# A change to a kernel

A Trainium2 kernel in raw Bass. Each change is traced through the code before it is run; then its result is given, and at the end why.

## The inputs

From the reference program:

~~~python
D_MODEL = 1024
BATCH = 1
SEQ = 1024
DEPTH = 2
GRID_W = 64
CTX_LEN = 256
MLA_HEADS = 8
MLA_NOPE = 64
MLA_ROPE = 32
MLA_V = 64
MLA_QK = MLA_NOPE + MLA_ROPE
MLA_WIDTH = MLA_HEADS * MLA_V
Q_RANK = 256
KV_RANK = 128
SC_WIDTH = 256
SC_K = 3
CF_WIDTH = 256
CF_K = 31
D_MIX = MLA_WIDTH + SC_WIDTH + CF_WIDTH
IN_SPLITS = (Q_RANK, KV_RANK, MLA_ROPE, MLA_WIDTH, SC_WIDTH, SC_WIDTH, SC_WIDTH, SC_WIDTH, 2 * CF_WIDTH, CF_WIDTH)
D_IN = Q_RANK + KV_RANK + MLA_ROPE + MLA_WIDTH + 4 * SC_WIDTH + 3 * CF_WIDTH
ROPE_THETA = 10000.0
Q_BLOCK = 128
EPS = 1e-6
LN_EPS = 1e-5
DEPTH_2 = 1
N_MOD = 6
ADA_SCALE = 0.5
DN_ALPHA = (2 * DEPTH_2) ** 0.25
DN_BETA = (8 * DEPTH_2) ** -0.25
SSD_HEADS = 8
SSD_HEAD_DIM = 64
SSD_INNER = SSD_HEADS * SSD_HEAD_DIM
SSD_GROUPS = 2
SSD_STATE = 128
SSD_CONV = 3
SSD_CHUNK = 128
SSD_XBC = SSD_INNER + 2 * SSD_GROUPS * SSD_STATE
RWKV_HEADS = 4
RWKV_HEAD_DIM = 64
RWKV_WIDTH = RWKV_HEADS * RWKV_HEAD_DIM
RWKV_DECAY_LORA = 64
GLA_HEADS = 4
def setup_inputs(seed=0):
    out = dict(first_inputs(seed))
    for name, value in second_inputs(seed + 1).items():
        if name != "x":
            out[name + "_2"] = value
    return out
def setup_inputs(seed=0):
    import zlib
    import numpy as np
    out = dict(_drawn_inputs(seed))
    spreads = {}
    factors = {'ctx': 3.96,
     'q_norm_w': 8.0,
     'kv_norm_w': 6.849,
     'q_head_norm_w': 8.0,
     'k_head_norm_w': 8.0,
     'cf_conv_b': 5.34,
     'cf_ln_w': 6.617,
     'cf_ln_b': 7.927,
     'cf_pw_b': 4.92,
     'ctx_2': 5.488,
     'c_ctx_2': 6.443,
     'ssd_conv_b_2': 23.3,
     'ssd_dt_bias_2': 81.76,
     'ssd_a_log_2': 2.678,
     'ssd_d_2': 38.528,
     'ssd_norm_w_2': 13.641,
     'rwkv_w2_2': 8.0,
     'rwkv_a0_2': 8.0,
     'rwkv_a2_2': 4.832,
     'rwkv_kk_2': 25.874,
     'rwkv_ka_2': 4.675,
     'rwkv_rk_2': 4.234,
     'rwkv_lnx_w_2': 36.89,
     'rwkv_lnx_b_2': 200.0,
     'gla_gu_2': 5.805,
     'gla_gb_2': 4.408,
     'gla_norm_w_2': 29.616,
     'ln2_b_2': 2.804}
    for name, (base, spread) in spreads.items():
        noise = np.random.default_rng([zlib.crc32(name.encode()), seed]).standard_normal(out[name].shape)
        drawn = base * np.exp(spread * noise) if base else spread * noise
        out[name] = jnp.asarray(drawn.astype(out[name].dtype))
    for name, factor in factors.items():
        out[name] = (out[name] * factor).astype(out[name].dtype)
    return out
~~~

## The kernel

This version passes the check below. Parts that the changes do not touch are left out, as marked.

~~~python
from contextlib import ExitStack, nullcontext
import numpy as np
import concourse.bass as bass
from concourse import mybir
F32 = mybir.dt.float32
U32 = mybir.dt.uint32
I32 = mybir.dt.int32
ALU = mybir.AluOpType
ACT = mybir.ActivationFunctionType
AX = mybir.AxisListType
P = 128
NCTX = 256
# ... lines 13 to 21 left out
PW = 1328
# ... lines 23 to 35 left out
    parts, at, n = [], {}, 0
# ... lines 37 to 42 left out
        at[name] = (n, a.shape[1])
# ... lines 44 to 99 left out
    at, n = {}, 0
    for name, a, l in COLUMNS:
        at[name] = n
        n += int(np.prod(shapes[a] if l is None else shapes[a][1:])) // P
    return at, n
def lay_columns(inputs):
    return np.concatenate([np.asarray(inputs[a] if l is None else inputs[a][l], np.float32).reshape(-1, P).T for _, a, l in COLUMNS], 1)
# ... lines 107 to 120 left out
    def hit(self, *name):
        c = self.count
        c.n += 1
        self.mine = c.n
        if name:
            c.known[self.scope + name] = c.n
        return c.sem
# ... lines 128 to 131 left out
    def at(self, *name):
        c = self.count
        return c.sem, (1 if c.dry else c.known[self.scope + name])
    def own(self):
        return self.count.sem, self.mine or max(self.count.n, 1)
class Landing:
# ... lines 138 to 143 left out
    def hit(self, *name):
        i, r = self.n % len(self.sems), self.n // len(self.sems)
        self.n += 1
        self.known[name] = (i, 16 * (r + 1))
        return self.sems[i]
    def at(self, *name):
        i, v = (0, 16) if self.dry else self.known[name]
        return self.sems[i], v
    def landed(self):
        k = len(self.sems)
        new = {i % k: 16 * (i // k + 1) for i in range(self.told, self.n)}
        self.told = self.n
        return [(self.sems[i], v) for i, v in new.items()]
class Dry:
    def op(self, *a, **k):
        return self
    matmul = transpose = activation = tensor_copy = tensor_tensor = tensor_scalar = op
    scalar_tensor_tensor = tensor_reduce = reciprocal = memset = dma_start = op
    indirect_dma_start = then_inc = wait_ge = sem_inc = max = max_index = match_replace = op
    tensor_tensor_scan = bn_stats = bn_aggr = op
    tensor = vector = scalar = gpsimd = sync = op
    def value_load(self, *a, **k):
        return 0
    def If(self, cond):
        return nullcontext()
def weave(*lanes):
    lanes = list(lanes)
    while lanes:
        for g in list(lanes):
            if next(g, "end") == "end":
                lanes.remove(g)
def staged(*lanes):
    lanes, t = sorted(lanes, key=lambda x: x[0]), 0
    while lanes:
        for lane in list(lanes):
            if lane[0] <= t and next(lane[1], "end") == "end":
                lanes.remove(lane)
        t += 1
def steps(g):
    for _ in g:
        pass
def paced(g, counts):
    for n in counts:
        for _ in range(n):
            if next(g, "end") == "end":
                return
        yield
def build(nc, A, out):
    with ExitStack() as ctx:
        sem = lambda name: ctx.enter_context(nc.semaphore(name))
        ar = ctx.enter_context(nc.sbuf_tensor("arena", [P, ARENA], F32))
        ps = ctx.enter_context(nc.psum_tensor("banks", [P, 8 * 512], F32))
        sems = {n: sem(n) for n in ("tensor_done", "vector_done", "scalar_done", "gpsimd_done", "stage_open",
                                    "rest_tensor_done", "rest_vector_done", "rest_scalar_done", "rest_gpsimd_done")}
        for name, n in (("loaded", 40), ("stored", 24), ("rest_loaded", 12), ("rest_stored", 8)):
            sems[name] = [sem(f"{name}{i}") for i in range(n)]
        shapes = {"u1": [DIN, T], "kr_d": [T, 32], "y_d": [D, T], "z_d": [T, 512], "dt_d": [T, 16],
                  "rk_d": [T, 1024], "lo_d": [384, T], "g_d": [T, 512], "gd_d": [32, T], "og_d": [T, 256], "x_d": [D, T],
                  "q_d": [NT * QK, HN * P], "k_d": [QK, HN * T], "v_d": [T, 512],
                  "h_d": [NX + 4 * P, D], "r_d": [NX + 4 * P, D], "r1_d": [NX + 4 * P, D], "l_d": [P * 256, 2]}
        B = {n: nc.dram_tensor(n, s, F32).ap() for n, s in shapes.items()}
        B["e_d"] = nc.dram_tensor("e_d", [P, 2], I32).ap()
        known = {}
        dry = [Dry() for _ in range(5)]
        program(None, A, B, out, ar, ps, sems, known, *dry)
        program(nc, A, B, out, ar, ps, sems, known, nc.tensor, nc.vector, nc.scalar, nc.gpsimd, nc.sync)
def program(nc, A, B, out, ar, ps, sems, known, pe, dve, act, pool, sp):
    dry = nc is None
    count = lambda name: Count(sems[name], known.setdefault(name, {}), dry)
    TC, VC, SC, GC = (count(f"{n}_done") for n in ("tensor", "vector", "scalar", "gpsimd"))
    landing = lambda name: Landing(sems[name], known.setdefault(name, {}), dry)
# ... lines 215 to 227 stand in the diff
            e.wait_ge(sems["stage_open"], gates)
    def reg(o, n, p=P):
        return ar[0:p, o:o + n]
    def bank(b, n=512, p=P):
        return ps[0:p, 512 * b:512 * b + n]
    _, cat = host_constants()
    CN = A["consts"].shape[1] - A["columns"]
    CONST = ARENA - CN
    def cm(name, rows=P):
        o, n = cat[name]
        return ar[0:rows, CONST + o:CONST + o + n]
    ident, ones = cm("id"), cm("ones")
    V0 = CONST - A["columns"]
    cols = {name: V0 + o for name, o in A["column_at"].items()}
    def col(name, j=0, n=1):
        return reg(cols[name] + j, n)
    MODS = [V0 - 100, V0 - 200]
    ACOL = V0 - 264
    LIM = ACOL - 16
    SPARE = 46048
    X = reg(XR, 10240).rearrange("p (k t) -> p k t", k=KT)
    H = reg(HR, 10240).rearrange("p (k t) -> p k t", k=KT)
    class modulation:
        def __init__(self, S, wdram, bias, cn, ccn, n, wbuf, nbuf, dst, columns):
            self.a = (S, wdram, bias, cn, ccn, n, wbuf, nbuf, dst)
            self.nblk, self.nj = n // 512, n // P
            self.cs = reg(ACOL - 16, 16).rearrange("p (k c) -> p k c", c=2)
            self.row = reg(wbuf + 4096 * nbuf, 512)
            self.m = dst
            self.columns = columns
            self.groups = [(r, min(4, self.nblk - r)) for r in range(0, self.nblk, 4)]
        def slot(self, q):
            wbuf, nbuf = self.a[6:8]
            return reg(wbuf + 4096 * (q % nbuf), 4096).rearrange("p (h n) -> p h n", h=2)
        def sync(self, e):
            S, wdram, nbuf = self.a[0], self.a[1], self.a[7]
            Tn, Vn, Sn, Gn = points(S)
            q = 0
            for r, nb in self.groups:
                for k2 in range(0, KT, 2):
                    if q >= nbuf:
                        e.wait_ge(*Tn.at("mm", q - nbuf))
                    ld.turn(e)
                    e.dma_start(self.slot(q)[:, :, 0:512 * nb], wdram[P * k2:P * k2 + 256, 512 * r:512 * (r + nb)]
                                .rearrange("(h p) n -> p h n", p=P)).then_inc(ld.hit(S, "w", q), 16)
                    q += 1
                    yield
                yield
            yield
        def scalar(self, e):
            S, cn, ccn = self.a[0], self.a[3], self.a[4]
            Tn, Vn, Sn, Gn = points(S)
            e.activation(self.cs[:, :, 0], col(cn, 0, 8), ACT.Silu).then_inc(Sn.hit(), 1)
            e.activation(self.cs[:, :, 1], col(ccn, 0, 8), ACT.Silu).then_inc(Sn.hit("silu"), 1)
            for r, nb in self.groups:
                for _ in range(KT // 2 + 1):
                    yield
            yield
        def tensor(self, e):
            S = self.a[0]
            Tn, Vn, Sn, Gn = points(S)
            acc, turned = bank(6), bank(7)
            q = 0
            e.wait_ge(*Sn.at("silu"))
            for r, nb in self.groups:
# ... lines 293 to 305 left out
                for j in range(4):
                    i = e.transpose(turned[:, P * j:P * j + P], self.row[:, P * j:P * j + P], ident)
                i.then_inc(Tn.hit("turned", r), 1)
                yield
            yield
        def vector(self, e):
            S, bias = self.a[0], self.a[2]
            Tn, Vn, Sn, Gn = points(S)
            acc, turned = bank(6), bank(7)
            e.memset(self.row, 0.0).then_inc(Vn.hit(), 1)
            for gi, (r, nb) in enumerate(self.groups):
                for _ in range(KT // 2):
# ... lines 318 to 322 left out
                src = turned.rearrange("p (q b c) -> p b q c", q=4, b=4)[:, 0:nb, :, 0:2]
                e.wait_ge(*Tn.at("turned", r))
# ... lines 325 to 360 left out
    class normed:
        def __init__(self, S, src, dst, centre, eps, acol, scol, block, room, there, columns=lambda e: None, quick=False):
# ... lines 363 to 408 left out
        def vector(self, e):
            Tn, Vn, Sn, Gn = points(*self.name())
            n, rs, mean = self.n, self.room.rs[:, 0:self.n], self.room.mean
            for _ in range(2 if self.quick else 9):
# ... lines 413 to 445 left out
        def scalar(self, e):
            Tn, Vn, Sn, Gn = points(*self.name())
            rs, t0 = self.room.rs[:, 0:self.n], self.t0
            if self.centre:
                for _ in range(2 if self.quick else 9):
# ... lines 451 to 472 left out
    class tiling:
        def __init__(self, jobs):
# ... lines 475 to 492 left out
            self.stores = [n for n, t in enumerate(self.tiles) if t[1]["kind"] not in ("pad", "four")]
            self.place = {n: q for q, n in enumerate(self.stores)}
# ... lines 495 to 498 left out
    class project:
        def __init__(self, S, plan, src, norms, after, fine=None):
# ... lines 501 to 504 left out
            assert fine is None or fine % 4 == 0
        def bank(self, n):
            return bank(n % 4 if n < self.fine else n % 2)
# ... lines 508 to 549 left out
        def tensor(self, e):
# ... lines 551 to 587 left out
            assert not norms
        def scalar(self, e):
            S, plan = self.S, self.plan
            Tn, Vn, Sn, Gn = points(S)
            for n, (wi, jb, o, j, m, b) in enumerate(plan.tiles):
                f = ACT.Copy if jb["func"] is None else jb["func"]
# ... lines 594 to 614 left out
        def gpsimd(self, e, part=None):
            S, plan = self.S, self.plan
            Tn, Vn, Sn, Gn = points(S)
            for q in part or range(len(plan.stores)):
                n = plan.stores[q]
# ... lines 620 to 625 left out
    CB = 32768
# ... lines 627 to 630 left out
    class preparation:
        def __init__(self, l, last, into, final):
# ... lines 633 to 638 left out
            self.turns = {"k": table(2560), "q": table(CB + 11 * PW + 512)}
            self.krb = reg(CB + 11 * PW + 1056, 320).rearrange("p (j n) -> p j n", j=NT)
            assert CB + 11 * PW + 1056 + 320 <= LIM
# ... lines 642 to 649 left out
            assert 3136 + 3 * 2184 <= 10240
# ... lines 651 to 691 left out
        def row_sync(self, e, n):
# ... lines 693 to 708 left out
            for _ in range(3):
# ... lines 710 to 714 left out
            for _ in range(5):
# ... lines 716 to 788 left out
        def row_tensor(self, e, n):
# ... lines 790 to 804 left out
            for _ in range(4):
                yield
            e.wait_ge(*Vn.at("turned", n))
# ... lines 808 to 816 left out
        def row_scalar(self, e, n):
# ... lines 818 to 823 left out
            for g in range(2):
                e.wait_ge(*Tn.at("mm", n, g))
                src, q4 = self.mm[g].rearrange("p (h n) -> p h n", h=4), b["qt"][:, 4 * g:4 * g + 4, :]
                if kind == "q":
                    e.activation(q4, self.mm[g][:, 0:384].rearrange("p (h n) -> p h n", h=4), ACT.Copy).then_inc(Sn.hit("rows", n), 1)
                else:
                    e.activation(q4[:, :, 0:64], src[:, :, 0:64], ACT.Copy, scale=self.rkv[:, ti:ti + 1]).then_inc(Sn.hit(), 1)
                    if g == 0 and self.values_before(n) is not None:
                        e.wait_ge(*ld.at(self.S, "v", self.values_before(n)))
                    e.activation(b["v"][:, 256 * g:256 * g + 256].rearrange("p (h n) -> p h n", h=4), src[:, :, 64:128], ACT.Copy, scale=self.rkv[:, ti:ti + 1]).then_inc(Sn.hit("rows", n), 1)
# ... lines 834 to 850 left out
            for g in range(2):
                e.activation(b["out"][:, 4 * g:4 * g + 4, :], self.tr[g][0:QK, :].rearrange("p (h t) -> p h t", h=4), ACT.Copy, scale=self.scale_of[kind]).then_inc(Sn.hit("out", n), 1)
            yield
        def row_vector(self, e, n):
# ... lines 855 to 878 left out
            if ti >= 2:
# ... lines 880 to 885 left out
                e.tensor_tensor(x2, xc[:, :, 16:32], xs_[:, :, 0:16], ALU.add).then_inc(Vn.hit("turned", n), 1)
            else:
                e.wait_ge(*Vn.own())
                e.tensor_tensor(x, x, w32.unsqueeze(1).broadcast_to([P, HN, 32]), ALU.mult).then_inc(Vn.hit("turned", n), 1)
# ... lines 890 to 898 left out
    class first_into:
# ... lines 900 to 917 left out
        def jobs(self):
# ... lines 919 to 922 left out
            for ft in range(2):
                for i, nm in enumerate(("ca", "cg", "sc", "si", "sb")):
                    cbuf[nm, ft] = reg(CB + PW * (2 * i + ft), PW)
            cbuf["tmp"] = reg(CB + PW * 10, PW)
# ... lines 927 to 993 left out
        def gpsimd(self, e, *mod):
            e.wait_ge(*TC.of(mod[0]).at("mm", mod[1]))
            strips = reg(CB, 10 * PW).rearrange("p (i n) -> p i n", n=PW)
            for o, n in ((0, CO), (CO + NCTX, XO - CO - NCTX), (XO + NX, PW - XO - NX)):
# ... lines 998 to 1002 left out
            self.into.gpsimd(e, range(between, len(self.plan.stores)))
# ... lines 1004 to 1052 left out
    class conv_end:
        def __init__(self, l, last, cbuf, plan):
# ... lines 1055 to 1059 left out
            self.pw = reg(CB + 11 * PW, 512).rearrange("p (k n) -> p k n", k=2)
# ... lines 1061 to 1167 left out
    def attention(l, last):
        S = f"att{l}"
        Tn, Vn, Sn, Gn = points(S)
# ... lines 1171 to 1181 left out
        assert o <= LIM
# ... lines 1183 to 1193 left out
        def before(n, q, step=1):
# ... lines 1195 to 1226 left out
        def core_tensor(e):
# ... lines 1228 to 1237 left out
            def turned(n, q, j0, jn):
# ... lines 1239 to 1265 left out
            for n in range(N):
# ... lines 1267 to 1270 left out
                for part in parts(n):
                    turned(n, *part)
# ... lines 1273 to 1318 left out
        def core_scalar(e):
            def copied(n, q, j0, jn):
# ... lines 1321 to 1323 left out
                e.activation(ptr[n % 4][:, P * j0:P * (j0 + jn)], bank(3 + q)[:, 0:P * jn], ACT.Copy).then_inc(Sn.hit("turn", n, q), 1)
# ... lines 1325 to 1336 left out
        core_sync(sp), core_tensor(pe), core_vector(dve), core_scalar(act)
        final = parts(N - 1)[-1][0]
        class ended:
            def keys(self, e):
                e.wait_ge(*Tn.at("scores", N - 1, final))
            def turned(self, e):
# ... lines 1343 to 1348 left out
                self.all(e)
                e.wait_ge(*ld.at(S, "convolved"))
            def residual(self, e, b, k):
                if k == 0:
                    e.wait_ge(*ld.at(S, "x", b[0]))
        return ended()
    order = [list(range(NT)), [1, 0] + list(range(NT - 1, 1, -1))]
    h8 = lambda a: a.rearrange("p (h n) -> p h n", h=8)
    h4 = lambda a: a.rearrange("p (h n) -> p h n", h=4)
    v8 = lambda a: a.rearrange("p (g n) -> p g n", g=8)
    class Bump:
        def __init__(self, o):
            self.o = o
        def __call__(self, n, p=P):
            r = reg(self.o, n, p)
            self.o += n
            assert self.o <= LIM, (self.o, LIM)
            return r
    class Slots:
        def __init__(self, banks):
            self.banks, self.uses = banks, []
        def give(self, *use, but=None):
            if but is not None and self.banks[len(self.uses) % len(self.banks)] is but:
                self.uses.append(None)
            self.uses.append(use)
        def of(self, *use):
            return self.banks[self.uses.index(use) % len(self.banks)]
        def free(self, e, Vn, Sn, *use):
            q = self.uses.index(use) - len(self.banks)
            if q >= 0 and self.uses[q] is None:
                q -= len(self.banks)
            if q >= 0:
                for c in (Vn, Sn):
                    if c.has("free", *self.uses[q]):
                        e.wait_ge(*c.at("free", *self.uses[q]))
    def mixers(after):
        ssd, gla = "ssd", "gla"
        al = Bump(0)
        xs = al(5120).rearrange("p (j n) -> p j n", j=NT)
        bt = al(2560).rearrange("p (j n) -> p j n", j=NT)
        Y = al(4096).rearrange("p (j n) -> p j n", j=8)
        SS = [al(512), al(512)]
        la, dtt = al(160), al(160)
        ea, ed, et_, dte = al(320), al(320), al(160), al(320)
        dtb, alg, dsk = al(16), al(16), al(8)
        xer, yo = [al(512), al(512)], al(512)
        before = al.o
        lh, md, gm = [al(512), al(512)], [al(512) for _ in range(4)], [al(128) for _ in range(4)]
        xde = [al(512), al(512)]
        end_of = [dict(z=al(512), t=al(512), q=al(256)) for _ in range(2)]
        QK4 = al(5120).rearrange("p (j n) -> p j n", j=NT)
        og = al(2048).rearrange("p (j n) -> p j n", j=8)
        GS, GG, GSt = al(160), al(80), [al(64), al(64)]
        assert al.o <= CB
        al = Bump(before)
        gd, gu, gb_, gtmp = al(1280), al(128), [al(128), al(128)], al(2560)
        al = Bump(CB)
# ... lines 1406 to 1416 stand in the diff
        inflows = [n for n, (step, d) in enumerate(items) if step < NT - 1]
        outs = [n for n, (step, d) in enumerate(items) if order[d][step] >= 2]
        offs = [n for n in outs if items[n][0]]
        inner = [5, 6, 4, 7, 3, 8, 2, 9]
        final = [max(n for n, (step, d) in enumerate(items) if order[d][step] == ti) for ti in inner]
        masks = ((cm("le"), cm("gt"), cm("le")), (cm("ge"), cm("lt"), cm("ge")))
        def fm(i, ti):
            o = (CO if ti < 2 else XO - NCTX) + P * ti
            return xp[i][:, o:o + P]
        def hb(a, d, ti, full=True):
            o = (160 * d if full else 0) + 16 * ti + 8 * d
            return a[:, o:o + 8].unsqueeze(2).broadcast_to([P, 8, 64])
        def load_sync(e):
            def load(dst, src, *name):
                ld.turn(e)
                e.dma_start(dst, src).then_inc(ld.hit(*name), 16)
            for d in range(2):
                load(gd[32 * d:32 * d + 16, :], B["gd_d"][16 * d:16 * d + 16, :], gla, "gd", d)
                load(gu[32 * d:32 * d + 16, :], A["gla_gu_2"][0, d], gla, "gu", d)
                row_bcast(e, gb_[d], A["gla_gb_2"][0, d], gla, "gb", d)
            load(v3(dtt), B["dt_d"].rearrange("(j p) n -> p j n", p=P), ssd, "dt")
            row_bcast(e, dtb, A["ssd_dt_bias_2"][0].rearrange("a b -> (a b)"), ssd, "dtb")
            row_bcast(e, alg, A["ssd_a_log_2"][0].rearrange("a b -> (a b)"), ssd, "alg")
            row_bcast(e, dsk, A["ssd_d_2"][0], ssd, "dsk")
            load(QK4, B["g_d"].rearrange("(j p) n -> p j n", p=P), gla, "qk")
            load(og, B["og_d"][NCTX:T, :].rearrange("(j p) n -> p j n", p=P), gla, "og")
            row_bcast(e, gla_w, A["gla_norm_w_2"][0], gla, "w")
            row_bcast(e, ssd_w, A["ssd_norm_w_2"][0], ssd, "w")
            for r, ti in enumerate(inner):
                if r >= 2:
                    e.wait_ge(*GC.of("ends").at("z", r - 2))
                load(end_of[r % 2]["z"], B["z_d"][P * ti:P * ti + P, :], "ends", "z", r)
        def prepare_tensor(e):
            Tn, Vn, Sn, Gn = points("prep")
            for d in range(2):
                e.wait_ge(*ld.at(gla, "gd", d))
                e.wait_ge(*ld.at(gla, "gu", d))
                if d:
                    e.wait_ge(*Vn.at("gate", 0))
                for ti in range(NT):
                    op = e.matmul(ps[:, 2560 + 128 * ti:2560 + 128 * ti + 128], gd[32 * d:32 * d + 16, P * ti:P * ti + P], gu[32 * d:32 * d + 16, :], start=True, stop=True)
                op.then_inc(Tn.hit("gate", d), 1)
            for ti in range(NT):
                if ti >= 2:
                    e.wait_ge(*Sn.at("xs", ti - 2))
                for k in range(4):
                    op = e.transpose(bank(ti % 2)[:, P * k:P * k + P], fm(k, ti), ident)
                op.then_inc(Tn.hit("xs", ti), 1)
                if ti >= 2:
                    e.wait_ge(*Vn.at("bt", ti - 2))
                for k in range(2):
                    op = e.transpose(bank(3 + ti % 2)[:, P * k:P * k + P], fm(4 + k, ti), ident)
                op.then_inc(Tn.hit("bt", ti), 1)
            e.wait_ge(*Vn.at("la"))
            e.wait_ge(*Sn.at("xs", NT - 1))
            for d, (a, b_) in enumerate((("le", "gt"), ("ge", "lt"))):
                op = e.matmul(ps[:, 160 * d:160 * d + 160], cm(a), la, start=True, stop=True)
                op = e.matmul(ps[:, 512 + 160 * d:672 + 160 * d], cm(b_), la, start=True, stop=True)
            op = e.matmul(ps[:, 1024:1184], ones, la, start=True, stop=True)
            op.then_inc(Tn.hit("decay"), 1)
            e.wait_ge(*Vn.at("gla"))
# ... lines 1478 to 1485 left out
            e.wait_ge(*ld.at(gla, "qk"))
        def prepare_vector(e):
            Tn, Vn, Sn, Gn = points("prep")
            for d in range(2):
                e.wait_ge(*Tn.at("gate", d))
                e.wait_ge(*ld.at(gla, "gb", d))
                e.tensor_tensor(lav[:, d, :, :], ps[:, 2560:3840].rearrange("p (j n) -> p j n", j=NT), gb_[d].unsqueeze(1).broadcast_to([P, NT, P]), ALU.add).then_inc(Vn.hit("gate", d), 1)
            e.wait_ge(*Vn.own())
            e.tensor_scalar(gtmp, gla_, -1.0, None, ALU.mult).then_inc(Vn.hit(), 1)
            e.wait_ge(*Vn.own())
            e.tensor_tensor(gtmp, gtmp, gla_, ALU.min).then_inc(Vn.hit("gsoft"), 1)
            e.wait_ge(*ld.at(ssd, "dt"))
            e.wait_ge(*ld.at(ssd, "dtb"))
# ... lines 1499 to 1520 left out
            e.scalar_tensor_tensor(gla_, gla_, 0.0, gtmp, ALU.min, ALU.subtract).then_inc(Vn.hit(), 1)
            e.wait_ge(*Vn.own())
            e.tensor_scalar(gla_, gla_, 1.0 / 16.0, None, ALU.mult).then_inc(Vn.hit("gla"), 1)
# ... lines 1524 to 1542 left out
        def prepare_scalar(e):
            Tn, Vn, Sn, Gn = points("prep")
            for ti in range(2):
                e.wait_ge(*Tn.at("xs", ti))
                e.activation(xs[:, ti, :], bank(ti % 2), ACT.Copy).then_inc(Sn.hit("xs", ti), 1)
# ... lines 1548 to 1551 left out
            e.wait_ge(*ld.at(ssd, "alg"))
            e.activation(alg, alg, ACT.Exp).then_inc(Sn.hit("alg"), 1)
            for ti in range(2, NT):
                e.wait_ge(*Tn.at("xs", ti))
                e.activation(xs[:, ti, :], bank(ti % 2), ACT.Copy).then_inc(Sn.hit("xs", ti), 1)
# ... lines 1557 to 1566 left out
        def prepare_gpsimd(e):
            Tn, Vn, Sn, Gn = points("prep")
            e.wait_ge(*ld.at(ssd, "dsk"))
# ... lines 1570 to 1572 left out
            e.wait_ge(*ld.at(gla, "og"))
            e.wait_ge(*ld.at(gla, "w"))
# ... lines 1575 to 1580 left out
        class states:
            def vector(self, e):
                Tn, Vn, Sn, Gn = points(ssd)
# ... lines 1584 to 1609 left out
            def tensor(self, e):
                Tn, Vn, Sn, Gn = points(ssd)
# ... lines 1612 to 1629 left out
        class chunks32:
# ... lines 1631 to 1704 left out
                e.tensor_scalar(at(b["st"], cs[0]), GSd, GS[:, go + 4 + cs[0]:go + 5 + cs[0]], None, ALU.mult).then_inc(Vn.hit(), 1)
# ... lines 1706 to 1708 left out
                    e.scalar_tensor_tensor(dst, at(b["st"], c), GG[:, 40 * d + 4 * ti + c:40 * d + 4 * ti + c + 1], at(b["ds"], c), ALU.mult, ALU.add).then_inc(Vn.hit("state"), 1)
# ... lines 1710 to 1716 left out
            def scalar(self, e):
# ... lines 1718 to 1731 left out
                for c in range(4):
                    r = slice(32 * c, 32 * c + 32)
                    e.activation(b["kx"][r, P * c:P * c + P], b["k"][r, :], ACT.Copy).then_inc(Sn.hit("kx"), 1)
                if self.want:
# ... lines 1736 to 1738 left out
                    e.activation(b["kT"], self.A[:, 256:384], ACT.Copy).then_inc(Sn.hit(), 1)
                    for h in range(4):
                        r = slice(32 * h, 32 * h + 32)
                        e.activation(b["qx"][r, P * h:P * h + P], self.A[r, 128:256], ACT.Copy).then_inc(Sn.hit("qx"), 1)
                yield
        class inside:
# ... lines 1745 to 1806 left out
            def scalar(self, e):
                r, ti = self.r, self.ti
                Tn, Vn, Sn, Gn = points("inside", r)
                def wide(u):
# ... lines 1811 to 1815 left out
                    for h in range(4):
                        lac = 16 * ti + 8 * d + 4 * g + h
                        e.activation(lh[u % 2][:, P * h:P * h + P], masks[d][1], ACT.Copy, scale=la[:, lac:lac + 1]).then_inc(Sn.hit("lh", u), 1)
# ... lines 1819 to 1828 left out
        def gated(e, r):
            Tn, Vn, Sn, Gn = points("ends")
            ti = inner[r]
            for d in range(2):
                if VC.of(ssd).has("Y", ti, d):
                    e.wait_ge(*VC.of(ssd).at("Y", ti, d))
            e.wait_ge(*VC.of("inside", r).at("sum"))
            e.wait_ge(*ld.at("ends", "z", r))
            e.tensor_tensor(Y[:, ti - 2, :], Y[:, ti - 2, :], end_of[r % 2]["z"], ALU.mult).then_inc(Gn.hit("z", r), 1)
        def squared(e, r):
# ... lines 1839 to 1843 left out
            e.tensor_tensor(end_of[r % 2]["q"], y, y, ALU.mult).then_inc(Gn.hit("square", r), 1)
            e.wait_ge(*Gn.own())
            e.tensor_tensor(y, y, og[:, inner[r] - 2, :], ALU.mult).then_inc(Gn.hit("gla", r), 1)
        def ends_gpsimd(e):
            by = [(max(5 * r + 7, 2 * final[r] + 1), 0, r) for r in range(8)] + [(2 * final[r] + 5, 1, r) for r in range(8)]
            for _, kind, r in sorted(by):
                (gated, squared)[kind](e, r)
        def squares_scalar(e, r):
            Tn, Vn, Sn, Gn = points("ends")
            e.wait_ge(*Gn.at("z", r))
            for g in range(2):
                e.activation(end_of[r % 2]["t"][:, 256 * g:256 * g + 256], Y[:, inner[r] - 2, 256 * g:256 * g + 256], ACT.Square, scale=0.5, accum_out=S[:, 6 * r + g:6 * r + g + 1]).then_inc(Sn.hit("square", r), 1)
            yield
        def sums_vector(e, r):
            Tn, Vn, Sn, Gn = points("ends")
            e.wait_ge(*Gn.at("square", r))
            e.tensor_reduce(S[:, 6 * r + 2:6 * r + 6], h4(end_of[r % 2]["q"]), AX.X, ALU.add).then_inc(Vn.hit("sum", r), 1)
            yield
        groups = [(0, 6), (6, 8)]
        def roots_scalar(e, i):
            Tn, Vn, Sn, Gn = points("ends")
            a, b = groups[i]
            e.wait_ge(*Vn.at("var", i))
            e.activation(S[:, 6 * a:6 * b], S[:, 6 * a:6 * b], ACT.Sqrt).then_inc(Sn.hit("root", i), 1)
            yield
        def ends_vector(e):
            Tn, Vn, Sn, Gn = points("ends")
            def variances(i):
                a, b = groups[i]
                for r in range(a, b):
                    e.wait_ge(*Sn.at("square", r))
                    e.wait_ge(*Vn.at("sum", r))
                e.tensor_scalar(S[:, 6 * a:6 * b], S[:, 6 * a:6 * b], 1.0 / 64, 1e-5, ALU.mult, ALU.add).then_inc(Vn.hit("var", i), 1)
            def inverse(i):
                a, b = groups[i]
                e.wait_ge(*Sn.at("root", i))
                e.reciprocal(S[:, 6 * a:6 * b], S[:, 6 * a:6 * b]).then_inc(Vn.hit("rs", i), 1)
            def scaled(r):
                y, gy = Y[:, inner[r] - 2, :], GY[:, inner[r] - 2, :]
                e.wait_ge(*Vn.at("rs", int(r >= 6)))
                for g in range(2):
                    c = slice(256 * g, 256 * g + 256)
                    e.scalar_tensor_tensor(y[:, c], y[:, c], S[:, 6 * r + g:6 * r + g + 1], ssd_w[:, c], ALU.mult, ALU.mult).then_inc(Vn.hit("ssd", r), 1)
                e.wait_ge(*Gn.at("gla", r))
                e.tensor_tensor(h4(gy), h4(gy), S[:, 6 * r + 2:6 * r + 6].unsqueeze(2).broadcast_to([P, 4, 64]), ALU.mult).then_inc(Vn.hit("gla", r), 1)
            variances(0)
            yield
            e.wait_ge(*ld.at(ssd, "w"))
            inverse(0), scaled(0)
            yield
            for r in (1, 2, 3):
                scaled(r)
            steps(sums_vector(e, 6)), steps(sums_vector(e, 7))
            variances(1)
            scaled(4)
            inverse(1)
            for r in (5, 6, 7):
                scaled(r)
            yield
        def ends_tensor(e):
            Tn, Vn, Sn, Gn = points("ends")
            for r, ti in enumerate(inner):
                if r >= 2:
                    e.wait_ge(*Sn.at("out", r - 2))
                for name, nk, b, y in (("ssd", 4, r % 2, Y), ("gla", 2, 4 + r % 2, GY)):
                    e.wait_ge(*Vn.at(name, r))
                    for k in range(nk):
                        op = e.transpose(bank(b)[:, P * k:P * k + P], y[:, ti - 2, P * k:P * k + P], ident)
                    op.then_inc(Tn.hit(name, r), 1)
# ... lines 1913 to 1925 stand in the diff
            st.turn(e)
            e.dma_start(y_d[row0:row0 + P * nk, P * inner[r]:P * inner[r] + P].rearrange("(k p) t -> p k t", p=P),
                        buf[:, 0:P * nk].rearrange("p (k t) -> p k t", k=nk)).then_inc(st.hit(S, "y", r), 16)
        state = states()
        scans = [(2 * n, chunks32(n)) for n in range(len(items))]
        inners = [(5 * r, inside(r)) for r in range(8)]
        when = lambda r: max(5 * r + 7, 2 * final[r] + 1) + 2
        load_sync(sp)
        prepare_tensor(pe), prepare_vector(dve), prepare_scalar(act), prepare_gpsimd(pool)
        staged((0, state.tensor(pe)), *[(s, o.tensor(pe)) for s, o in scans + inners])
# ... lines 1936 to 1951 stand in the diff
        R, K, V, KK = (RK[:, :, 256 * i:256 * i + 256] for i in range(4))
        Y = al(2048).rearrange("p (j n) -> p j n", j=8)
        lo_ = [al(1280) for _ in range(3)]
        BS = al(40)
        rows = al(256 * 9)
        rb = [rows[:, 256 * i:256 * i + 256] for i in range(9)]
        w2, a2, g2 = al(256), al(256), al(256)
        mark = al.o
        mix = "rwkv"
        heads = lambda a: a.rearrange("p (g n) -> p g n", n=64)
        met = []
        for ti in (ti for step in zip(*order) for ti in step):
            if ti not in met:
                met.append(ti)
        def scan_sync(e):
            def load(dst, src, *name):
                ld.turn(e)
                e.dma_start(dst, src).then_inc(ld.hit(mix, *name), 16)
            srcs = [A["rwkv_w0_2"][0, 0], A["rwkv_a0_2"][0, 0], A["rwkv_w0_2"][0, 1], A["rwkv_a0_2"][0, 1], None, A["rwkv_ka_2"][0],
                    A["rwkv_rk_2"][0].rearrange("a b -> (a b)"), A["rwkv_lnx_w_2"][0], A["rwkv_lnx_b_2"][0]]
            parameter = lambda i: row_bcast(e, rb[i], srcs[i], mix, "row", i)
            tile = lambda ti: load(RK[:, ti, :], B["rk_d"][P * ti:P * ti + P, :], "tile", ti)
            assert all(RK.shape[2] * (ti + 1) <= 7680 for ti in met[0:3])
            for i, (nm, dst) in enumerate((("w2", w2), ("a2", a2))):
                load(lo_[i], B["lo_d"][P * i:P * i + P, :], "lo", i)
                load(dst, A[f"rwkv_{nm}_2"][0].rearrange("a k n -> (a k) n"), nm)
            parameter(0), parameter(1), parameter(5), tile(met[0])
            parameter(2), parameter(3), parameter(6), tile(met[1]), tile(met[2])
            yield
            for ti in met[3:]:
                tile(ti)
            load(lo_[2], B["lo_d"][256:384, :], "lo", 2)
            load(g2, A["rwkv_g2_2"][0], "g2")
            parameter(7), parameter(8)
        loads = scan_sync(sp)
        next(loads)
        yield
        def there(e, n, *parameters):
            for i in parameters if n < 2 else ():
                e.wait_ge(*ld.at(mix, "row", i))
            step, d = items[n]
            if next(i for i, (s_, f) in enumerate(items) if order[f][s_] == order[d][step]) == n:
                e.wait_ge(*ld.at(mix, "tile", order[d][step]))
        al.o = mark
        z3 = lambda a: a.rearrange("p (g v) -> p g v", g=2)
        h64 = lambda a: a.rearrange("p (h n) -> p h n", n=64)
        both4 = lambda nm: cm(nm).unsqueeze(1).broadcast_to([P, 4, 64])
        LEVELS = (2, 4, 8, 16, 32)
        PERIOD, LONG = 7, 18
        half = [slice(0, 64), slice(64, 128)]
        items = [(step, d) for step in range(NT) for d in range(2)]
        wanted = lambda step, d: order[d][step] >= 2
        class lane:
            def __init__(self, i):
                self.la2, self.kd, self.bb, self.acs, self.ep, self.em, self.ex = (al(n) for n in (512, 256, 256, 256, 256, 256, 256))
                self.sg, self.aa = self.la2[:, 0:256], self.la2[:, 256:512]
                self.al_, self.be, self.ka, self.rh = (al(256) for _ in range(4))
# ... lines 2009 to 2016 left out
                self.WT, self.X1, self.UB, self.q1 = (al(256) for _ in range(4))
# ... lines 2018 to 2186 left out
        def pre_scalar(e, n):
# ... lines 2188 to 2207 left out
            for q in range(2):
                w_ = 512 if want or q == 0 else 256
                e.wait_ge(*Tn.at("tr", n, q))
                e.activation(b.tr[:, 512 * q:512 * q + w_], sl.of("tr", n, q)[:, 0:w_], ACT.Copy).then_inc(Sn.hit("free", "tr", n, q), 1)
# ... lines 2212 to 2214 left out
            for li, s_ in enumerate(LEVELS):
                e.wait_ge(*Tn.at("x", n, li))
                e.activation(b.XX, sl.of("x", n, s_)[:, 0:256], ACT.Copy).then_inc(Sn.hit("free", "x", n, s_), 1)
                yield
                if s_ == 2:
                    e.wait_ge(*Tn.at("x1", n))
                    e.activation(b.X1, sl.of("x1", n)[:, 0:256], ACT.Copy).then_inc(Sn.hit("free", "x1", n), 1)
                yield
            e.wait_ge(*Tn.at("ub", n))
            for c, tp in enumerate(half):
                e.activation(b.WTv[:, :, tp], sl.of("wt", n, c)[:, 0:P].rearrange("p (g t) -> p g t", g=2), ACT.Copy, scale=-1.0).then_inc(Sn.hit("turned", n, c), 1)
            for c, tp in enumerate(half):
                e.activation(b.UB[tp, :], sl.of("wt", n, c)[tp, 256:512], ACT.Copy, scale=-1.0).then_inc(Sn.hit("free", "wt", n, c), 1)
# ... lines 2228 to 2269 left out
        def chain_tensor(e, n):
# ... lines 2271 to 2275 left out
            for ci, c in enumerate(s.chunks):
                tp = half[c]
                e.wait_ge(*Sn.at("turned", n, 1))
# ... lines 2279 to 2356 left out
        steps(loads)
# ... lines 2358 to 2362 left out
        gate()
        al.o = mark
        t1, t2, sq = ([al(1024), al(1024)] for _ in range(3))
# ... lines 2366 to 2374 left out
        def end_vector(e):
# ... lines 2376 to 2383 left out
            for i in range(2):
# ... lines 2385 to 2400 left out
                e.wait_ge(*Tn.at("gate", i))
                e.wait_ge(*Vn.own())
                e.tensor_tensor(t1[i], t1[i], gates[i], ALU.mult).then_inc(Vn.hit("y", i), 1)
        def end_scalar(e):
# ... lines 2405 to 2411 left out
            for i in range(2):
                for k in range(2):
                    e.wait_ge(*Tn.at("out", i, k))
                    e.activation(ybuf[i][:, 512 * k:512 * k + 512], columns[i][:, 512 * k:512 * k + 512], ACT.Copy).then_inc(Sn.hit("out", i, k), 1)
        def end_tensor(e):
            Tn, Vn, Sn, Gn = points(end)
            for i in range(2):
# ... lines 2419 to 2421 left out
                op.then_inc(Tn.hit("gate", i), 1)
# ... lines 2423 to 2436 left out
        gate()
    ALPHA = 2.0 ** 0.25
    XB = TB3[1:]
    def moe_sparse(m2):
# ... lines 2441 to 2446 left out
        al = Bump(6144 * SLOTS)
# ... lines 2448 to 2452 left out
        al = Bump(20480)
        rwt = al(512).rearrange("p (k n) -> p k n", k=KT)
        rbr = al(64)
        SC_, SELS, MR, MK, CW, DST = (al(512) for _ in range(6))
# ... lines 2457 to 2476 left out
        assert al.o <= 6144 * SLOTS
# ... lines 2478 to 2480 left out
        ssg, shd, shT = ([sh(256), sh(256)] for _ in range(3))
# ... lines 2482 to 2488 left out
        def route_sync(e):
# ... lines 2490 to 2500 left out
            for q in range(9):
                if q < 8:
                    e.wait_ge(*SC.of("shared").at("turned", turn_at["H", q]))
# ... lines 2504 to 2517 left out
        def route_tensor(e):
# ... lines 2519 to 2529 left out
            for _ in range(2):
# ... lines 2531 to 2549 left out
            steps(shared)
        def route_scalar(e):
# ... lines 2552 to 2555 left out
            steps(shared_scalar(e))
        def route_vector(e):
# ... lines 2558 to 2704 left out
            steps(shared)
# ... lines 2706 to 2725 left out
        def shared_tensor(e):
            Tn, Vn, Sn, Gn = points("shared")
            def turn_rows(kind, ti):
                n = turn_at[kind, ti]
                if n:
                    e.wait_ge(*Sn.at("turned", n - 1))
# ... lines 2732 to 2735 left out
                op.then_inc(Tn.hit("turned", n), 1)
# ... lines 2737 to 2766 left out
        def shared_scalar(e):
            Tn, Vn, Sn, Gn = points("shared")
            def rows_out(kind, ti):
                n = turn_at[kind, ti]
                e.wait_ge(*Tn.at("turned", n))
# ... lines 2772 to 2775 left out
                e.activation((stg if kind == "H" else xst)[ti % 2], both, ACT.Copy, scale=1.0 if kind == "H" else ALPHA).then_inc(Sn.hit("turned", n), 1)
            for q in range(9):
# ... lines 2778 to 2783 left out
                if q:
# ... lines 2785 to 2788 left out
                    e.activation(shT[p % 2], HBK[:, 0:256], ACT.Copy).then_inc(Sn.hit("hT", p), 1)
                    rows_out("X", p)
                yield
        def shared_vector(e):
            Tn, Vn, Sn, Gn = points("shared")
            for q in range(9):
# ... lines 2795 to 2799 left out
                if q:
# ... lines 2801 to 2806 left out
                    e.wait_ge(*Sn.at("turned", turn_at["X", p]))
# ... lines 2808 to 2810 left out
        route_sync(sp), route_tensor(pe), route_vector(dve), route_scalar(act), route_gpsimd(pool)
        gate()
        al = Bump(mark)
        xg = [al(1024) for _ in range(3)]
        xT = [al(1024) for _ in range(2)]
        sgr = [al(256) for _ in range(2)]
        hd = [al(256) for _ in range(2)]
        hT = [al(256) for _ in range(2)]
        og = [al(1024) for _ in range(3)]
        ABK = [bank(0), bank(1)]
        XBK = ps[:, 1024:2048]
        class blocks:
            def __init__(self, S, q0, turns, word, counts, ld, st):
# ... lines 2824 to 2826 left out
                whose = [i for i, n in enumerate(turns) for _ in range(n)]
# ... lines 2828 to 2834 left out
                assert max(turns) <= 13 or turns[0] == max(turns) <= 16
# ... lines 2836 to 2946 left out
            def scalar(self, e):
                S, q0, q1 = self.S, self.q0, self.q1
                Tn, Vn, Sn, Gn = self.points()
                def turn_x(q):
# ... lines 2951 to 2953 left out
                    e.activation(xT[(q - q0) % 2][:, 512:1024], XBK[:, 512:1024], ACT.Copy).then_inc(Sn.hit("xT", q), 1)
                def turn_h(q):
# ... lines 2956 to 2958 left out
                    e.activation(hT[(q - q0) % 2], HBK[:, 0:256], ACT.Copy).then_inc(Sn.hit("hT", q), 1)
# ... lines 2960 to 2971 left out
        most.sync(sp), most.tensor(pe), most.vector(dve), most.scalar(act), most.gpsimd(pool)
        gate()
# ... lines 2974 to 2989 left out
        def rest_sync(e):
            with more(e):
# ... lines 2992 to 2994 left out
                for s, v in rst.landed():
# ... lines 2996 to 3002 left out
        if dry:
            rest_tensor(pe), rest_vector(dve), rest_scalar(act), rest_gpsimd(pool), rest_sync(sp)
        low = Bump(0)
        rr, r1 = ([low(1024) for _ in range(8)] for _ in range(2))
# ... lines 3007 to 3056 left out
        end_sync(sp), end_vector(dve), end_scalar(act)
        gate()
    def beginning():
# ... lines 3060 to 3063 left out
        ld.turn(sp)
        sp.dma_start(reg(V0, CN + A["columns"]), A["consts"]).then_inc(ld.hit("consts"), 16)
        for e in (pe, dve, act):
            e.wait_ge(*ld.at("consts"))
        tok.load(sp), steps(mod.sync(sp))
        first.into.weight(sp, 0), first.sync(sp)
# ... lines 3070 to 3073 left out
    def first_to_second(ended):
# ... lines 3075 to 3079 left out
        ended.keys(sp)
        outp.weight(sp, 0), outp.weight(sp, 1)
        ended.all(sp)
        steps(mod.sync(sp))
        first.into.weight(sp, 0), first.sync(sp)
# ... lines 3085 to 3091 left out
    xp = [reg(CB + PW * i, PW) for i in range(8)]
    def second_columns(e, Vn, group):
        for g, at, of in ((0, 0, 8), (2, 8, 32)):
# ... lines 3095 to 3097 left out
    class mixing:
        ORDER = [2, 3, 0, 1, 4, 5, 6, 7, 8]
        def __init__(self, plan, strips, slot):
# ... lines 3101 to 3106 left out
            assert o + 294 <= LIM
# ... lines 3108 to 3115 left out
        def turned(self, n):
            return self.ORDER[n] < 6
        def place(self, n):
            return sum(self.turned(i) for i in range(n))
        def emptied(self, e, n):
            if self.turned(n):
                e.wait_ge(*TC.of("in2").at("turned", n))
# ... lines 3123 to 3172 left out
        def row_tensor(self, e, n):
            Tn, Vn, Sn, Gn = points("in2")
            e.wait_ge(*Vn.at("mix", n))
            for q, (t0, w_) in enumerate(self.groups):
# ... lines 3177 to 3182 left out
                Tn.note("turned", n)
                yield
        def strip_scalar(self, e, n):
# ... lines 3186 to 3194 left out
            e.activation(o[:, 0:NCTX], a[:, CO:CO + NCTX], ACT.Copy, scale=self.own[:, i:i + 1]).then_inc(Sn.hit(), 1)
            e.activation(o[:, NCTX:T], a[:, XO:XO + NX], ACT.Copy, scale=self.own[:, 9 + i:10 + i]).then_inc(Sn.hit("own", n), 1)
            for _ in range(3):
                yield
            if not self.turned(n):
# ... lines 3200 to 3206 left out
            for q, (t0, w_) in enumerate(self.groups):
# ... lines 3208 to 3213 left out
                e.activation(rows[:, t0:t0 + w_, :], bank(6 + u % 2)[:, 0:P * w_].rearrange("p (j n) -> p j n", j=w_), ACT.Copy).then_inc(Sn.hit("group", u), 1)
                Sn.note("rows", n)
                yield
        def keys_scalar(self, e, n):
# ... lines 3218 to 3222 left out
            for _ in range(4):
# ... lines 3224 to 3230 left out
        def strip_sync(self, e, n):
# ... lines 3232 to 3234 left out
            if self.turned(n):
# ... lines 3236 to 3251 left out
        def tensor_lanes(self, e):
            return [(at + 3, self.row_tensor(e, n)) for n, at in enumerate(self.starts) if self.turned(n)]
# ... lines 3254 to 3258 left out
    def second_to_third(ended):
# ... lines 3260 to 3268 left out
        acc = reg(CB + 10 * PW, T)
        strips = [reg(CB + PW * i, PW) for i in range(9)]
# ... lines 3271 to 3285 left out
        def gpsimd(e):
            Tn, Vn, Sn, Gn = points("in2")
            e.wait_ge(*TC.of("mod2").at("mm", 4 * len(mod.groups) - 1))
            strips = reg(CB, 8 * PW).rearrange("p (i n) -> p i n", n=PW)
            for o, n in ((0, CO), (CO + NCTX, XO - CO - NCTX), (XO + NX, PW - XO - NX)):
# ... lines 3291 to 3296 left out
        def convolve(e):
# ... lines 3298 to 3303 left out
            for i in range(8):
                x_, t_ = xp[i], reg(CB + (8 + i % 2) * PW, PW)
# ... lines 3306 to 3312 left out
        def activated(e):
            Tn, Vn, Sn, Gn = points("in2")
            lo, hi = CO, XO + NX
            for i in range(8):
                e.wait_ge(*Vn.at("conv", i))
                e.activation(xp[i][:, lo:hi], reg(CB + (8 + i % 2) * PW, PW)[:, lo:hi], ACT.Silu).then_inc(Sn.hit("conv", i), 1)
                yield
                yield
        ended.keys(sp)
        outp.weight(sp, 0), outp.weight(sp, 1)
        ended.all(sp)
        tok.load(sp), steps(mod.sync(sp))
        into.weight(sp, 0)
        staged((0, into.sync(sp)), *mixes.sync_lanes(sp, -16))
# ... lines 3327 to 3331 left out
    def third_out():
        quarters = [(t0, 256) for t0 in range(NCTX, T, 256)]
        outp = out_project("out2", A["w_out_2"][0], quarters, m2, lambda e, b: e.wait_ge(*ld.at("out2", "y", b[0])))
        spare = Bump(CB)
        rooms = [Room([spare(512) for _ in range(4)], spare(512), spare(512), [bank(q), bank(q + 1)]) for q in (4, 6)]
# ... lines 3337 to 3353 left out
        sync(sp)
# ... lines 3355 to 3358 left out
    gate()
    first_to_second(attention(0, False))
    gate()
    second_to_third(attention(1, True))
    gate()
    scan = rwkv()
    mixers(scan)
    steps(scan)
    third_out()
    gate()
# ... lines 3369 to 3376 left out
def make(nc, inputs):
# ... lines 3378 to 3382 left out
    args["column_at"], args["columns"] = host_columns({name: inputs[name].shape for _, name, _ in COLUMNS})
# ... lines 3384 to 3400 left out
~~~

## The check

Each version is built for the chip and then run in the instruction-level simulator with its race detector on. The run must end, and the outputs must be finite and agree with the reference within bounds. A version can fail by a data race, a semaphore race, a deadlock, NaN or inf, wrong values, a read of memory that it has not written, or a refusal by the build. The simulator fills memory that was never written with NaN and refuses most reads of bytes that still belong to an earlier tile.

## Change 1, to the kernel above

~~~diff
--- before.py
+++ after.py
@@ -215,13 +215,13 @@
     ld, st = landing("loaded"), landing("stored")
     points = lambda *s: (TC.of(*s), VC.of(*s), SC.of(*s), GC.of(*s))
     gates = 0
-    def gate():
+    def gate(stores=True):
         nonlocal gates
         gates += 1
         for c in (TC, VC, SC, GC):
             if c.n:
                 sp.wait_ge(c.sem, c.n)
-        for s, v in ld.landed() + st.landed():
+        for s, v in ld.landed() + (st.landed() if stores else []):
             sp.wait_ge(s, v)
         sp.sem_inc(sems["stage_open"], 1)
         for e in (pe, dve, act, pool):
@@ -1406,11 +1406,13 @@
         sets = [dict(acs=al(128), q=al(128), k=al(128), kT=al(128), qx=al(512), kx=al(512), sc=al(512), st=al(256), ds=al(256)) for _ in range(2)]
         assert al.o <= CB + 4 * PW
         al = Bump(CB)
-        gend = [al(256), al(256)]
+        turned = [al(768) for _ in range(5)]
+        assert al.o <= CB + 4 * PW
         al = Bump(CB + 8 * PW)
         GY = al(2048).rearrange("p (j n) -> p j n", j=8)
         gla_ = al(2560)
         ssd_w, gla_w, S = al(512), al(256), al(48)
+        turned += [gla_[:, 768 * i:768 * i + 768] for i in range(3)]
         lav = gla_.rearrange("p (d j n) -> p d j n", d=2, j=NT)
         v3 = lambda a: a.rearrange("p (j n) -> p j n", j=NT)
         items = [(step, d) for step in range(NT) for d in range(2)]
@@ -1913,13 +1915,12 @@
         def ends_scalar(e):
             Tn, Vn, Sn, Gn = points("ends")
             for r in range(8):
-                if r >= 2:
-                    e.wait_ge(*st.at("ssd", "y", r - 2))
-                    e.wait_ge(*st.at("gla", "y", r - 2))
+                if r == 4:
+                    steps(roots_scalar(e, 1))
                 e.wait_ge(*Tn.at("ssd", r))
-                e.activation(end_of[r % 2]["t"], bank(r % 2), ACT.Copy).then_inc(Sn.hit("ssd", r), 1)
+                e.activation(turned[r][:, 0:512], bank(r % 2), ACT.Copy).then_inc(Sn.hit("ssd", r), 1)
                 e.wait_ge(*Tn.at("gla", r))
-                e.activation(gend[r % 2], bank(4 + r % 2)[:, 0:256], ACT.Copy).then_inc(Sn.hit("gla", r), 1)
+                e.activation(turned[r][:, 512:768], bank(4 + r % 2)[:, 0:256], ACT.Copy).then_inc(Sn.hit("gla", r), 1)
                 Sn.note("out", r)
         def store_turned(e, S, r, row0, nk, buf):
             e.wait_ge(*SC.of("ends").at(S, r))
@@ -1936,16 +1937,16 @@
         staged((0, state.vector(dve)), *[(s, o.vector(dve)) for s, o in scans + inners],
                *[(2 * final[r] + 6, sums_vector(dve, r)) for r in range(6)], (41, ends_vector(dve)))
         staged(*[(s, o.scalar(act)) for s, o in scans + inners], *[(when(r), squares_scalar(act, r)) for r in range(7)],
-               (41, roots_scalar(act, 0)), (when(7), squares_scalar(act, 7)), (45, roots_scalar(act, 1)))
+               (41, roots_scalar(act, 0)), (when(7), squares_scalar(act, 7)))
         ends_gpsimd(pool)
         ends_tensor(pe)
         ends_scalar(act)
         for r in range(8):
-            store_turned(pool, "ssd", r, 0, 4, end_of[r % 2]["t"])
-            store_turned(pool, "gla", r, 768, 2, gend[r % 2])
+            store_turned(pool, "ssd", r, 0, 4, turned[r][:, 0:512])
+            store_turned(pool, "gla", r, 768, 2, turned[r][:, 512:768])
         sp.wait_ge(*VC.of("inside", 7).at("sum"))
         next(after)
-        gate()
+        gate(stores=False)
     def rwkv():
         al = Bump(0)
         RK = al(10240).rearrange("p (j n) -> p j n", j=NT)
~~~

### Trace

1. Hunks, in order.
 - `gate(stores=True)`: with False the `st.landed()` waits are skipped.
 - Buffers: `gend` goes; five `turned` tiles of 768 words start at `CB`, and three lie in `gla_`.
 - `ends_scalar`: the two `st.at(..., r - 2)` waits go, `roots_scalar(e, 1)` runs at r == 4, and outputs go to `turned[r]`.
 - The lane `(45, roots_scalar(act, 1))` goes.
 - Stores on `pool` read `turned[r]`; the closing call becomes `gate(stores=False)`.

2. Addresses. `CB` = 32768 and `PW` = 1328. Five tiles are 3840 words, 32768..36608; the assert needs at most 32768 + 5312, so it holds. `GY` starts at 43392 and ends at 45440. `gla_` is 45440..48000, so `turned[5..7]` fill 45440..47744, 2304 of 2560 words. `ssd_w`, `gla_w` and `S` begin at 48000 and are untouched. `xp[4]` starts at 38080, above the last `CB` tile. No extra allocation grows the arena.

3. Does `turned[0..4]` overwrite live `sets`? One set is 4·128 + 3·512 + 2·256 = 2560 words. `turned[0]` covers acs, q, k, kT and half of qx; `turned[2]` covers sc and st; `turned[3]` crosses into set 1; `turned[4]` covers set 1's qx and half of its kx. The ScalarE write for r waits on `Tn.at("ssd", r)`. `ends_tensor(pe)` is issued after every staged tensor lane, and the Trainium skill's TensorE page states that MATMULs start and complete in program order. The hit therefore follows all tensor reads of sets and of `gla_`. ScalarE writes of kx and qx precede the chunk matmuls that read them, which must wait for them, so the same hit covers these writes too.

4. VectorE on the sets: chunk 18 or 19 could still read st or ds when r = 2 is written. `ends_vector` starts at stage 41; its third step, at 43, issues `scaled(1..3)`. Chunk 19 starts at stage 38; the third step also runs `sums_vector(e, 6)`, which needs `squared(6)`. The bodies at 1631 to 1704 and 1839 to 1843 are left out, so the exact last read is not visible. TensorE's final chunk matmuls must consume sc and st before the r = 0 transposes complete, which covers most of it. No visible conflict remains.

5. Does the moved root deadlock? ScalarE now issues squares through r = 7 (stage 44), then copies r = 0..3, then waits for `var` 1. VectorE order: `scaled(0)`, `scaled(1..3)`, sums 6 and 7, `variances(1)`, `scaled(4)`, `inverse(1)`, `scaled(5..7)`. Copies 0..3 need `ssd` and `gla` 0..3, all ahead of `variances(1)`. TensorE at r = 2 needs `out` 0, and at r = 3 needs `out` 1; both precede. Then root 1 releases `inverse(1)`. Copy 4 needs `scaled(4)`, which uses `rs` 0, and TensorE needs `out` 2. Copies 6 and 7 use `rs` 1. No cycle closes.

6. Banks: TensorE writes bank r % 2 and 4 + r % 2, and for r >= 2 waits on `Sn.at("out", r - 2)`. `Sn.note("out", r)` still follows both copies, so reuse is ordered, and `roots_scalar` between copies 3 and 4 touches only `S`.

7. Do the dropped `st.at` waits matter inside the loop? Each `turned[r]` is written once, so none is reused. `store_turned` waits `SC.of("ends").at(S, r)` for r = 0..7, and both copies carry those names. `end_of[r % 2]["t"]` is now written only by `squares_scalar`, on one engine.

8. Semaphores: the skipped `st.landed()` leaves `told` unchanged, so the next plain `gate()`, after the scan, collects the sixteen stores. `st.turn` is left out; 24 semaphores exist for 16 stores. The rows of `y_d` are read only after later full gates.

9. What may overwrite `turned` before that later gate? After `gate(stores=False)` the engines pass `stage_open` with the Pool DMAs possibly still reading 32768..36608 and 45440..47744. Queue issue on `pool` is not completion: the DMA page of the Trainium skill gives only the full semaphore count as proof of landing. The early loads of `next(after)` end below 19240, so they miss.

10. The scan's memory: RK 10240, Y 2048, `lo_` 3840, BS 40, rows 2304 and w2, a2, g2 768 give `mark` = 19240. `al.o = mark` then places the `lane` buffers contiguously. Printed fields: 2048 (la2 to ex), 1024 (al_, be, ka, rh), 1024 (WT, X1, UB, q1). `b.tr` is addressed to 512·1 + 512 = 1024 and `b.XX` takes 256. If these are separate allocations, a lane is at least 5376 words; lines 2009 to 2016 are left out and may add more.

11. How many lanes? Two minimal lanes end at 29992, under `CB`; two reach it at 6764 words each. Three minimal lanes end at 35368, inside `turned[0..3]`. `PERIOD, LONG = 7, 18` suggests that an item starts every 7 stages and its preparation lasts 18, so items 0, 1 and 2 overlap at stages 14 to 18. With two lanes, item 2 would write item 0's buffers before stage 18. Three or more are the likelier reading, though the count itself is not printed.

12. Is the third lane's first write ordered behind the stores? Item 2's writes are reached after the gate through engine waits on `ld`, `Vn`, `Sn` and `Tn`. No printed line of the scan names `st`, and the diff adds no such wait. Only `steps(loads)` and the following `gate()` come later, and that gate stands after the scan. A store of `turned[3]` (35072..35840) or `turned[0]` could then still read bytes that an engine is overwriting.

13. Weighing: the internal order of the ends closes, as do the moved root, banks and semaphore counts. The riskiest access is the Pool store reading `turned` past a gate that no longer waits for it, against lane buffers growing from 19240. The overlap rests on a lane count that printed lines suggest but do not prove; if the lanes stop under 32768 the version passes. The forecast is a data race between the stores and the scan's first writes in its higher lanes.

Verdict before the run: it fails with a data race (chance of passing: 44 in 100).

### Result

The version failed with a data race.

~~~text
RaceCondition: Single-core race (core 0)
WRITE(arena) without proper synchronization with prior op READ(arena) that updates stored6 to 80, but this WRITE only waited on stored6 >= 64. The prior op is SDMA packets on SWDGE queue 0 (qPoolDynamic) engines 0,1,2,3,4,5,6,7,8,9,10,11,12,13,14,15 (#102 on engine 0).
Prior Instruction I-20738 :  PL DMACopy wait:S[stored6]>=64 out=[dt.float32@y_d_set+512:[[1280, 128], [163840, 4], [1, 128]]] in=[dt.float32@arena_set+34304:[[52900, 128], [128, 4], [1, 128]]] queue=qPoolDynamic mode=Copy oob_is_err=True cce_op=AluOpType.bypass single_packet=False ant_dge_precooked=False  update:S[stored6]+=16
Current Instruction I-27618 : ACT Activation out=[dt.float32@arena_set+34612:[[52900, 128], [1, 8]]] in=[dt.float32@banks_set+1792:[[4096, 128], [1, 8]], 0, 1, 0] func=ActivationFunctionType.Exp  update:S[scalar_done]++1
~~~

## Trying a fix

Step 12 found it. The pending read at 34304 is `turned[2]`, the "ssd" store that takes stored6 to 80; I-27618, an Exp on ACT, writes 34612..34620 having waited only for 64. A repair needs room whose next writer, `sp`, waits for the stores.

~~~diff
--- before.py
+++ after.py
@@ -1407,11 +1407,9 @@
         assert al.o <= CB + 4 * PW
         al = Bump(CB)
-        turned = [al(768) for _ in range(5)]
-        assert al.o <= CB + 4 * PW
+        turned = [reg(3072 + 768 * r, 768) for r in range(8)]
         al = Bump(CB + 8 * PW)
         GY = al(2048).rearrange("p (j n) -> p j n", j=8)
         gla_ = al(2560)
         ssd_w, gla_w, S = al(512), al(256), al(48)
-        turned += [gla_[:, 768 * i:768 * i + 768] for i in range(3)]
         lav = gla_.rearrange("p (d j n) -> p d j n", d=2, j=NT)
         v3 = lambda a: a.rearrange("p (j n) -> p j n", j=NT)
@@ -1948,4 +1946,6 @@
         next(after)
         gate(stores=False)
+        for s, v in st.landed():
+            sp.wait_ge(s, v)
     def rwkv():
         al = Bump(0)
@@ -1973,5 +1973,5 @@
             parameter = lambda i: row_bcast(e, rb[i], srcs[i], mix, "row", i)
             tile = lambda ti: load(RK[:, ti, :], B["rk_d"][P * ti:P * ti + P, :], "tile", ti)
-            assert all(RK.shape[2] * (ti + 1) <= 7680 for ti in met[0:3])
+            assert all(RK.shape[2] * (ti + 1) <= 3072 for ti in met[0:3])
             for i, (nm, dst) in enumerate((("w2", w2), ("a2", a2))):
                 load(lo_[i], B["lo_d"][P * i:P * i + P, :], "lo", i)
~~~

The tiles take 3072..9216, inside `RK` but past tiles 0, 1 and 2. Only loads that `sp` issues after its new waits refill them; `stage_open` is raised earlier. Tiles 0 to 5 lie on `xs` and `bt`, likely dead after `squares_scalar` 7; tiles 6 and 7 cover `Y` rows already transposed by r = 6. A late hidden read of `xs` or `bt`, or an early hidden write of `RK`, is the remaining risk, and a modest one. Chance of passing: 85 in 100.

The patched version passed the check.

The run confirms that the new room and the waits on `sp` clear the race; the patched version was not run on a chip. It cures the fault: engines still pass `stage_open` without the stores, and `sp` alone waits. Such room is not the only repair: a plain `gate()` would also order the scan's writes after the stores, but it would take back the skipped wait; that was not run. Given up is the overlap of loading tiles `met[3:]`, `lo_[2]`, `g2` and parameters 7 and 8 with all sixteen stores. That nothing else writes that room early rests on left-out lines. The tightened assert was not tested alone.

## Why change 1 failed

Rule, from the DMA page of the Trainium skill: a DMA's full semaphore count shows that its data has landed, and so that its reads are done; its issue, or a lower count, does not. Before the change the plain `gate()` waited on every count from `st.landed()` before SP raised `stage_open`.

A chip would be exposed too: no wait orders the overwrite after the store's read, so `y_d` can receive scan data. Whether timing makes that happen there is not run.

The trace in hindsight. Steps 9 to 12 decided it: the skipped store wait, the Pool DMAs that may still read `turned`, and scan buffers growing from 19240. Recounted, `mark` 19240, a lane of at least 5376 words, 29992 after two lanes and 35368 after three all agree.

Step 11 rested on a guess, since the lane count and part of the lane's buffers are left out. The result settles the doubt that mattered: something after the gate does write above 32768. It does not settle the number of lanes. Step 12 offered `turned[3]` or `turned[0]` as examples, and the reported store reads `turned[2]`, within the span that step 11 gave.

Step 4 stayed open on left-out lines. The patched version moves those copies off the sets, so its pass does not settle that step; the failing run reported nothing there before it stopped.

To carry over. When a stage barrier stops waiting for stores, list the SBUF ranges those stores still read. Check that whatever writes those ranges next is ordered after the stores' reads, for instance by a wait for their full counts.
